# A change to a kernel

A Trainium2 kernel in Tile. Each change is traced through the code before it is run; then its result is given, and at the end why.

## The inputs

From the reference program:

~~~python
D_MODEL = 1024
BATCH = 1
SEQ = 256
DEPTH = 2
GRID_W = 64
CTX_LEN = 256
HEAD_DIM = 64
N_HEADS = D_MODEL // 128
N_KV_HEADS = N_HEADS // 4
GQA_GROUP = N_HEADS // N_KV_HEADS
ATTN_WIDTH = N_HEADS * HEAD_DIM
KV_WIDTH = N_KV_HEADS * HEAD_DIM
WINDOW = 128
BLOCK = 128
ROPE_THETA = 10000.0
HYENA_ORDER = 2
HYENA_WIDTH = D_MODEL // 4
SHORT_CONV = 3
FILTER_BANDS = 16
FILTER_EMB = 2 * FILTER_BANDS + 1
FILTER_HIDDEN = 64
DECAY_TARGET = 1e-2
FAST_DECAY_PCT = 0.3
SLOW_DECAY_PCT = 1.5
FNET_WIDTH = D_MODEL // 4
FNET_GROUPS = 4
FNET_GROUP_DIM = FNET_WIDTH // FNET_GROUPS
N_BRANCHES = 3
Q_END = ATTN_WIDTH
K_END = Q_END + KV_WIDTH
V_END = K_END + KV_WIDTH
HY_END = V_END + (HYENA_ORDER + 1) * HYENA_WIDTH
FN_END = HY_END + FNET_WIDTH
IN_WIDTH = FN_END + N_BRANCHES * D_MODEL
D_FF = 256 * ((8 * D_MODEL // 3 + 255) // 256)
N_EXPERTS = 8
TOP_K = 2
EPS = 1e-6
kernel_name = "hybrid_dit_swa_hyena_fnet_moe"
~~~

The reference program's inputs, by name, type and shape:

~~~text
x: float32 [1, 256, 1024]
c: float32 [1, 1024]
ctx: float32 [1, 256, 1024]
c_ctx: float32 [1024]
w_ada: float32 [2, 1024, 6144]
b_ada: float32 [2, 6144]
norm1_g: float32 [2, 1024]
norm2_g: float32 [2, 1024]
w_in: float32 [2, 1024, 4864]
q_norm_g: float32 [2, 64]
k_norm_g: float32 [2, 64]
attn_sink: float32 [2, 8]
hy_conv_w: float32 [2, 3, 1, 768]
hy_conv_b: float32 [2, 768]
hy_filt_w1: float32 [2, 33, 64]
hy_filt_b1: float32 [2, 64]
hy_filt_freq1: float32 [2, 64]
hy_filt_w2: float32 [2, 64, 64]
hy_filt_b2: float32 [2, 64]
hy_filt_freq2: float32 [2, 64]
hy_filt_w3: float32 [2, 64, 1024]
hy_bias: float32 [2, 2, 256]
w_proj_attn: float32 [2, 512, 1024]
w_proj_hyena: float32 [2, 256, 1024]
w_proj_fnet: float32 [2, 256, 1024]
w_out: float32 [2, 1024, 1024]
ffn_w_gate: float32 [1, 1024, 2816]
ffn_w_up: float32 [1, 1024, 2816]
ffn_w_down: float32 [1, 2816, 1024]
moe_router: float32 [1, 1024, 8]
moe_w_gate: float32 [1, 8, 1024, 2816]
moe_w_up: float32 [1, 8, 1024, 2816]
moe_w_down: float32 [1, 8, 2816, 1024]
~~~

## The kernel

This version passes the check below. Parts that the changes do not touch are left out, as marked.

~~~python
import math
from contextlib import ExitStack, contextmanager
import numpy as np
import concourse.bass as bass
import concourse.tile as tile
from concourse import mybir
F32 = mybir.dt.float32
F32R = mybir.dt.float32r
BF16 = mybir.dt.bfloat16
I32 = mybir.dt.int32
AF = mybir.ActivationFunctionType
OP = mybir.AluOpType
AX = mybir.AxisListType
D = 1024
KD = D // 128
L = 256
NH, NKV, HD = 8, 2, 64
HW = 256
E = 8
FF = 2816
NFG = FF // 256
NFK = FF // 128
EPS = 1e-6
TWO_PI = 2.0 * math.pi
MAGIC = 12582912.0
C1 = 6.28125
C2 = float(np.float32(np.round((TWO_PI - C1) * 2.0 ** 21) / 2.0 ** 21))
C3 = float(np.float32(TWO_PI - C1 - C2))
PI_LO = 3.1415925
NEG = -1e30
CAP = 128
NW = 54
NKEPT = 8
# ... lines 34 to 39 stand in the diff
    def __init__(self, b, parts):
        self.b, self.parts = b, parts
        self.items, self.chains = [], []
        self.before = None
        self.count = 0
        self.live = 0
        self.last = None
    def item(self, chunks, mms, evac, same=False):
        if same:
            ch = self.last
        else:
            ch = [dict(src=c, get=None, users=0) for c in chunks]
        for c in ch:
            c["users"] += 1
        self.last = ch
        self.items.append((ch, mms, evac))
    def keep(self, src):
        c = dict(src=src, get=None, users=1)
        self.items.append(([c], [], lambda ps: self.b.ready.append(c["get"])))
    def tick(self):
# ... lines 60 to 62 left out
        for c in list(self.chains):
            if next(c, self) is self:
                self.chains.remove(c)
    def load(self, c):
        c["get"] = self.b.chunk(*c["src"])
        self.live += 1
    def ahead(self):
        for ch, _, _ in self.items:
            for c in ch:
                if c["get"] is None:
                    if self.live >= 3:
                        return
                    self.load(c)
    def go(self):
        self.ahead()
        while self.items:
            ch, mms, evac = self.items[0]
            for c in ch:
                if c["get"] is None:
                    self.load(c)
            ps = self.b.mm() if mms else None
            for i, mm in enumerate(mms):
# ... lines 85 to 87 left out
            self.items.pop(0)
# ... lines 89 to 96 left out
class Builder:
# ... lines 98 to 100 left out
    def pool(self, name, bufs=1, **kw):
        return self.es.enter_context(self.tc.tile_pool(name=name, bufs=bufs, **kw))
    def W(self, dt=F32, name="w"):
        return self.work.tile([128, 512], dt, name=name, tag="w")
    def X(self, dt=F32):
        return self.xp.tile([128, 512], dt, name="x", tag="x", bufs=8)
    def V(self, dt=F32):
# ... lines 108 to 113 left out
        return self.spare.pop(dt)
    def mm(self):
        return self.psum.tile([128, 512], F32, name="mm", tag="mm", bufs=3)
    def ax(self):
        return self.psum.tile([128, 512], F32, name="ax", tag="ax", bufs=4)
    def copy(self, out, in_):
        self.nc.scalar.activation(out, in_, AF.Copy)
# ... lines 121 to 132 left out
    def ring(self):
        if self.extra:
            self.turn += 1
        raw, hl = (self.stream, 4), (self.stream, 3)
        if self.extra:
            if self.turn % (4 + XRAW) < XRAW:
                raw = self.extra, XRAW
            if self.turn % (3 + XHL) < XHL:
                hl = self.extra, XHL
        return raw, hl
    def raw(self):
        return self.stream.tile([128, 1024], F32, name="raw", tag="raw", bufs=4)
    def next(self, src, nk):
        return self.ready.pop(0) if self.ready else self.chunk(src, nk)
    def chunk(self, src, nk, cols=512):
        n = nk * cols
        (rp, nraw), (pool, nhl) = self.ring()
        raw = rp.tile([128, 1024], F32, name="raw", tag="raw", bufs=nraw)
        dma = self.dma = self.nc.sync.dma_start(raw[:, :n], src)
        if self.last_dma is not None:
            self.order(dma, self.last_dma)
        hi = pool.tile([128, 1024], F32R, name="whi", tag="whi", bufs=nhl)
        lo = pool.tile([128, 1024], F32R, name="wlo", tag="wlo", bufs=nhl)
        for c in range(0, n, 1024):
            e = min(n, c + 1024)
            self.split(raw[:, c:e], hi[:, c:e], lo[:, c:e])
        def get(k, c0, c1):
            s = slice(k * cols + c0, k * cols + c1)
            return hi[:, s], lo[:, s]
        return get
# ... lines 163 to 224 stand in the diff
        def step(k, x):
# ... lines 226 to 235 stand in the diff
                raw = [r[:, 0:512], r[:, 512:1024]]
            for j in (2 * x, 2 * x + 1):
                nc.tensor.matmul(st["ps"][32 * j:32 * j + 32, :], self.cs[:, k, :],
                                 raw[j % 2], start=(k == 0), stop=(k == KD - 1),
                                 tile_position=(0, 32 * j), skip_group_check=True)
            if x == 0:
                return
            if k == KD - 1:
                sb = self.W()
                self.copy(sb, st["ps"])
                pt = self.ax()
                for i in range(4):
                    nc.tensor.transpose(pt[:, i * 128:(i + 1) * 128], sb[:, i * 128:(i + 1) * 128], self.ident)
                m = self.mod[l]
                v4 = pt.rearrange("p (i j c) -> p j i c", i=4, j=4)
                for v in range(2):
                    o = m[:, v, 16 * g:16 * g + 16].rearrange("p (j i) -> p j i", j=4)
                    b = self.bada[:, l, 16 * g:16 * g + 16].rearrange("p (j i) -> p j i", j=4)
                    nc.vector.tensor_tensor(o, v4[:, :, :, v], b, OP.add)
                if g in (0, 2):
                    i, c0 = (0, 8) if g == 0 else (1, 32)
                    for v in range(2):
                        nc.vector.scalar_tensor_tensor(self.A[l][i][:, v, :], m[:, v, c0:c0 + 8], 1.0,
                                                       self.vec[:, l, 8 * i:8 * i + 8], OP.add, OP.mult)
        return [lambda k=k, x=x: step(k, x) for k in range(KD) for x in range(2)]
    def sumsq_add(self, k, c):
        nc = self.nc
        if k == 0:
            nc.scalar.activation(self.acc[:, c], self.xT[k][:, c], AF.Square)
            return
        sq = self.W()
        nc.scalar.activation(sq[:, c], self.xT[k][:, c], AF.Square)
        nc.gpsimd.tensor_tensor(self.acc[:, c], self.acc[:, c], sq[:, c], OP.add)
# ... lines 269 to 272 left out
    def new_h(self, cols):
        self.h = ([self.V(F32R) for _ in range(KD)], [self.V(F32R) for _ in range(KD)])
        self.hctx = self.h
        if self.packed and cols > 256:
            self.hctx = ([self.V(F32R) for _ in range(KD)], [self.V(F32R) for _ in range(KD)])
    def rstd_steps(self, half, out):
        nc = self.nc
        c0 = 256 * half
        def first():
            ps = self.ax()
            for j in range(2):
                nc.tensor.matmul(ps[:, j:j + 1], self.acc[:, c0 + j * 128:c0 + (j + 1) * 128], self.ones[:, 0:1],
                                 start=True, stop=True)
            v = self.small.tile([128, 8], F32, name="var", tag="var", bufs=2)
            nc.vector.tensor_scalar(v[:, :2], ps[:, :2], 1.0 / D, EPS, OP.mult, OP.add)
            out.append(self.rsqrt(v, 2))
        def second():
            y = out.pop()
            out.append(self.ax())
            for j in range(2):
                nc.tensor.transpose(out[0][:, j * 128:(j + 1) * 128], y[:, j:j + 1].to_broadcast([128, 128]), self.ident)
# ... lines 294 to 303 left out
    def prenorm(self, half):
        bc = self.rstd(half)
        for k in range(KD):
            if not half:
                self.xr.append(self.W())
            c = slice(256 * half, 256 * half + 256)
            self.nc.vector.tensor_tensor(self.xr[k][:, c], self.xT[k][:, c], bc[:, :256], OP.mult)
    def modulate(self, l, i, half, k, f):
        nc = self.nc
        hi, lo = self.hslices(half)[k]
        sh = 0 if i == 0 else 24
        A, b = self.A[l][i][:, half, k:k + 1], self.mod[l][:, half, sh + k:sh + k + 1]
        nc.scalar.activation(hi, f, AF.Identity, bias=b, scale=A)
        nc.vector.tensor_scalar(f, f, A, b, OP.mult, OP.add)
        return lo, f, hi.bitcast(F32), OP.subtract
    def scaled(self, l, i, half, k):
        t = self.V()[:, :256]
        self.nc.scalar.activation(t, self.xT[k][:, 256 * half:256 * half + 256], AF.Copy, scale=self.A[l][i][:, half, k:k + 1])
        self.xs[half][k] = t
    def norm_steps(self, l, i, half):
        nc = self.nc
        out, late = [], []
        sh = 0 if i == 0 else 24
        def tile(k):
            t = self.xs[half][k]
            nc.vector.tensor_tensor(t, t, out[0][:, :256], OP.mult)
            hi, lo = self.hslices(half)[k]
            b = self.mod[l][:, half, sh + k:sh + k + 1]
            nc.scalar.activation(hi, t, AF.Identity, bias=b)
            late.append((lo, t, b, hi.bitcast(F32), OP.add, OP.subtract))
            while len(late) > (k < KD - 1):
                nc.vector.scalar_tensor_tensor(*late.pop(0))
        return self.rstd_steps(half, out) + [lambda k=k: tile(k) for k in range(KD)]
    def norm(self, l, i, halves):
        for half in halves:
# ... lines 339 to 347 left out
    def group_K(self, chunks, rhs, cols, evac, pool, ntile=4, hooks={}):
        ps = [pool() for _ in range(ntile)]
        tot = sum(c[1] for c in chunks)
        k0 = 0
        for ci, (src, nk) in enumerate(chunks):
            get = self.next(src, nk)
# ... lines 354 to 358 left out
            for t, k in order:
                kk = k0 + k
# ... lines 361 to 363 left out
            k0 += nk
# ... lines 365 to 370 left out
    def kept(self, srcs, room=None):
        w = []
        for ap in srcs:
            raw = self.raw()
            self.nc.sync.dma_start(raw[:, :512], ap)
            hi, lo = (room.pop(), room.pop()) if room else (self.W(F32R), self.W(F32R))
            self.split(raw[:, :512], hi, lo)
            w.append((hi, lo))
        return w
    def group_R(self, w, rhs, halves, evac, hooks={}):
        n = len(w)
        for half in range(halves):
            c = slice(256 * half, 256 * half + 256)
            ps = [self.any() for _ in range(4)]
# ... lines 385 to 392 left out
    def any(self):
        self.flip = not self.flip
        return self.mm() if self.flip else self.ax()
# ... lines 396 to 400 left out
    def in_order(self):
        bb = self.nc.cur_bb.bb
        n = len(bb.instructions)
        yield
        last = {}
        for i in bb.instructions[n:]:
            e = last.get(i.engine)
            if e is not None:
                self.tc.add_manual_dep(i, e.name, mybir.DependencyInfo(
                    mybir.DependencyClass.NoSync, mybir.DependencyReason.DATA), reason="order")
            last[i.engine] = i
    def fill(self, n):
        for _ in range(n):
            if self.filler:
                self.filler.pop(0)()
    def filter_mlp(self):
        nc, a = self.nc, self.a
        w, sc = self.filt, self.fsc
        ps = self.ax()
        nc.tensor.matmul(ps[:, 0:256], w[0:64, 0:128], w[0:64, 256:512], start=True, stop=True)
        u = self.W()
        h = self.W()
        h2 = self.cp.tile([128, 256], F32, name="h2T")
        def sine(out, src, b, f):
            t, n, u_ = u[:, 0:256], u[:, 256:512], h[:, 256:512]
            nc.vector.tensor_scalar(u_, src, b, f, OP.add, OP.mult)
            nc.vector.tensor_scalar(t, u_, 1.0 / TWO_PI, MAGIC, OP.mult, OP.add)
            nc.vector.tensor_scalar(n, t, -MAGIC, None, OP.add)
            nc.vector.scalar_tensor_tensor(t, n, -C1, u_, OP.mult, OP.add)
            nc.vector.scalar_tensor_tensor(u_, n, -C2, t, OP.mult, OP.add)
            nc.vector.scalar_tensor_tensor(t, n, -C3, u_, OP.mult, OP.add)
# ... lines 432 to 437 stand in the diff
        self.h2T = h2
    def big(self, dt):
        return self.bigp.tile([128, 2048], dt, name="big", tag="big", bufs=2)
    def mid(self):
        return self.bigp.tile([128, 1024], F32R, name="mid", tag="mid", bufs=2)
    def load_split(self, name, cols, q, big=False, new=None, room=None):
        new = new or self.W
        if big:
            t = self.big(F32R)
            room = t[:, :cols], t[:, 1024:1024 + cols]
        parts = []
        for c in range(0, cols, 512):
            e = min(512, cols - c)
            r = self.W()
            q.dma_start(r[:, :e], self.a[name][:, c:c + e])
            h, l = (x[:, c:c + e] for x in room) if room else (new(F32R)[:, :e], new(F32R)[:, :e])
            self.split(r[:, :e], h, l)
            parts.append((h, l))
        def get(c0, c1):
# ... lines 457 to 477 stand in the diff
            for d in range(2):
                ps = self.ax()
                nc.tensor.matmul(ps, self.h2T[64 * l:64 * l + 64, tt * 128:(tt + 1) * 128],
                                 w3[d][64 * l:64 * l + 64, :], start=True, stop=True)
                t = self.W()
                nc.vector.tensor_tensor(t.rearrange("p (o c) -> p o c", o=2), ps.rearrange("p (o c) -> p o c", o=2),
                                        dec[:, None, tt * 256:tt * 256 + 256].to_broadcast([128, 2, 256]), OP.mult)
                if d == 1 and tt == 0:
                    nc.vector.memset(t[0:1, :], 0.0)
                h.append(t)
                ab = self.W()
                nc.scalar.activation(ab, t, AF.Abs)
                if acc is None:
                    acc = ab
                else:
                    nc.gpsimd.tensor_tensor(acc, acc, ab, OP.add)
            yield
            for op, lst in ((OP.add, S), (OP.subtract, Df)):
                r = self.W()
                nc.vector.tensor_tensor(r, h[0], h[1], op)
# ... lines 498 to 506 stand in the diff
            for tt in range(2):
                f = Fm(tt, fc) if fc >= 0 else F2(256 * tt - 128 * (fc + 1), 256 * tt - 128 * fc)
                self.mm3(ps, f, src[tt], start=(tt == 0), stop=(tt == 1))
            nc.vector.tensor_tensor(tabs[i], ps, rinv, OP.mult)
            if wb:
                nc.gpsimd.tensor_tensor(tabs[i], tabs[i], bias, OP.add)
            if l == 1:
                nc.gpsimd.dma_start(self.tabd[i], tabs[i])
            yield
    def short_conv(self, l, m, ps, S):
        nc = self.nc
        pad = self.work.tile([128, 520], F32, name="pad", tag="pad", bufs=2)
        p3 = pad[:, :516].rearrange("p (s t) -> p s t", s=2)[:, :S, :]
        nc.gpsimd.memset(p3[:, :, 0:1], 0.0)
        nc.gpsimd.memset(p3[:, :, 257:258], 0.0)
        self.copy(p3[:, :, 1:257], ps[:, :256 * S].rearrange("p (s t) -> p s t", s=S))
        o = self.V()
        o3 = o[:, :256 * S].rearrange("p (s t) -> p s t", s=S)
        v = self.vec[:, l]
        w = [v[:, 16 + 3 * m + j:17 + 3 * m + j] for j in range(3)]
        nc.scalar.activation(o3, p3[:, :, 0:256], AF.Identity, bias=v[:, 34 + m:35 + m], scale=w[0])
        nc.vector.scalar_tensor_tensor(o3, p3[:, :, 1:257], w[1], o3, OP.mult, OP.add)
        nc.vector.scalar_tensor_tensor(o3, p3[:, :, 2:258], w[2], o3, OP.mult, OP.add)
        return o
    def to_rows(self, src, S):
        out = []
        for tt in range(2):
            ps = self.ax()
            for s in range(S):
                for ct in range(2):
                    c = 256 * s + 128 * ct
                    self.nc.tensor.transpose(ps[:, c:c + 128], src[ct][:, 256 * s + 128 * tt:256 * s + 128 * tt + 128],
                                             self.ident)
            out.append(ps)
        return out
    def long_conv(self, z, tabs, o, S, Fm):
# ... lines 543 to 547 left out
        def tb(i):
            return tabs[i][:, None, 256 * o:256 * o + 256].to_broadcast([128, S, 256])
        def forward(p):
            ps = [self.ax(), self.ax()]
            for q in range(2):
                for tt in range(2):
                    self.mm3(ps[q][:, :n], Fm(tt, 128 * p + 256 * q), (z[tt][0][:, :n], z[tt][1][:, :n]),
                             start=(tt == 0), stop=(tt == 1))
            return ps
        def times(p, ps):
# ... lines 558 to 560 left out
            for q, a, b, op in ((0, ta, tbm, OP.subtract), (1, tbm, td, OP.add)):
# ... lines 562 to 565 left out
                out.append(t)
            return out
        def finish(p, ts):
            for q, t in enumerate(ts):
# ... lines 570 to 581 left out
    def gated(self, forward, gates, n):
        out, ps, ts = [], [], []
        for i in range(4):
            if i < 2:
                ps.append(forward(i))
            if 0 < i < 3:
                t = self.V()
                self.nc.vector.tensor_tensor(t[:, :n], ps[i - 1][:, :n], gates[i - 1][:, :n], OP.mult)
                ts.append(t)
            if i > 1:
                out.append(self.halves(ts[i - 2], n))
            yield
        return out
    def hyena(self, l, gts, z, S, Fm, IF, tabs, out):
# ... lines 596 to 599 left out
        for ps in pz:
            hi, lo = self.V(F32R), self.V(F32R)
            self.split(ps[:, :n], hi[:, :n], lo[:, :n])
            zr.append((hi, lo))
# ... lines 604 to 609 left out
        for ps in pg:
            r = self.V()
            self.copy(r[:, :n], ps[:, :n])
            g1r.append(r)
        Y = yield from self.long_conv(zr, tabs, 0, S, Fm)
        def inverse1(tt):
            ps = self.ax()
# ... lines 617 to 621 left out
        Y = yield from self.long_conv(z1, tabs, 1, S, Fm)
        def inverse2(ct):
            ps = self.ax()
            for s in range(S):
                c = 256 * s + 128 * ct
# ... lines 627 to 633 left out
    def fnet(self, u, S, CB, CL, out):
        hi, lo = [[self.V(F32R) for _ in range(2)] for _ in range(2)]
        last = None
        for i in range(S):
            pv = []
            for tt in range(2):
                ps = self.ax()
                j = 128 * (2 * i + tt)
                for ct in range(2):
                    self.mm3(ps[:, 256 * ct:256 * ct + 256], (u[ct][0][:, j:j + 128], u[ct][1][:, j:j + 128]),
                             CB(0, 256), start=True, stop=True)
                pv.append(ps)
# ... lines 646 to 649 left out
            for ps in pv:
                vh, vl = self.W(F32R), self.W(F32R)
                self.split(ps, vh, vl)
                V.append((vh, vl))
            yield
            ps = self.ax()
            for ct in range(2):
                for tt in range(2):
                    v = V[tt]
                    for q in range(2):
                        c = 256 * ct + 128 * q
                        self.mm3(ps[:, 256 * ct:256 * ct + 256], (v[0][:, c:c + 128], v[1][:, c:c + 128]),
                                 CL(512 * tt + 256 * q, 512 * tt + 256 * q + 256),
                                 start=(tt == 0 and q == 0), stop=(tt == 1 and q == 1))
            def last(ps=ps, d=slice(256 * i, 256 * i + 256)):
                for ct in range(2):
                    self.split(ps[:, 256 * ct:256 * ct + 256], hi[ct][:, d], lo[ct][:, d])
            yield
        last()
        out += list(zip(hi, lo))
        yield
    def rope_tables(self, l):
        nc = self.nc
        T = self.small.tile([128, 2, 2, 2, HD], F32, name="ropet", tag="ropet", bufs=1)
        G = self.small.tile([128, 2, HD], F32, name="gsc", tag="gsc", bufs=1)
        nc.vector.tensor_scalar(G[:, 0], self.gqk[:, l, 0], HD ** -0.5, None, OP.mult)
        nc.vector.tensor_copy(G[:, 1], self.gqk[:, l, 1])
        for qk in range(2):
            g = G[:, qk]
            for tt in range(2):
                nc.vector.tensor_tensor(T[:, qk, tt, 0, :], self.rope[:, tt, 0, :], g, OP.mult)
                gv = g.rearrange("p (a h i) -> p a h i", a=2, h=2)
                tv = T[:, qk, tt, 1, :].rearrange("p (a h i) -> p a h i", a=2, h=2)
                rv = self.rope[:, tt, 1, :].rearrange("p (a h i) -> p a h i", a=2, h=2)
# ... lines 684 to 686 left out
    def head_norm(self, q):
        nc = self.nc
        sq = self.W()
        nc.scalar.activation(sq, q, AF.Square)
        ss = self.small.tile([128, 8], F32, name="ss", tag="ss", bufs=4)
        nc.vector.reduce_sum(ss, sq.rearrange("p (h d) -> p h d", d=HD), axis=AX.X)
        nc.vector.tensor_scalar(ss, ss, 1.0 / HD, EPS, OP.mult, OP.add)
        r = self.rsqrt(ss, 8)
        yield
        q3 = q.rearrange("p (h d) -> p h d", d=HD)
        nc.vector.tensor_tensor(q3, q3, r[:, :, None].to_broadcast([128, 8, HD]), OP.mult)
# ... lines 698 to 707 left out
    def queries(self, g, j0, q, tabs, QT):
        nc = self.nc
        T, G = tabs
        sq = yield from self.head_norm(q)
# ... lines 712 to 737 left out
    def keys(self, kall, tabs, KT):
        nc = self.nc
        T, G = tabs
        sq = yield from self.head_norm(kall)
        of = self.W()
# ... lines 743 to 768 left out
    def attend(self, l, j, g, hp, kts, QT, KT, VV, oT):
# ... lines 770 to 772 left out
        k0 = kts[0] * 128
# ... lines 774 to 853 left out
    def mixers(self, l):
# ... lines 855 to 865 left out
        def Fm(tt, c):
# ... lines 867 to 878 left out
        self.last_dma = None
# ... lines 880 to 882 left out
        for _ in self.rest:
# ... lines 884 to 887 left out
        def tile(src, evac):
            def mm(ps, get, ks):
                for k in ks:
                    self.mm3(ps[:, :n], get[0](k, 0, 128), (hh[k][:, :n], hl[k][:, :n]), start=(k == 0), stop=(k == 7))
            run.item([(src, KD, 128)], [lambda ps, get: mm(ps, get, range(4)), lambda ps, get: mm(ps, get, range(4, 8))], evac)
# ... lines 893 to 902 left out
        tabs = self.rope_tables(l)
# ... lines 904 to 927 left out
        raw = []
# ... lines 929 to 987 left out
        steps = [(j, g, hp) for j in range(nq) for g in range(2) for hp in range(2)]
# ... lines 989 to 999 left out
        run.before = launch
# ... lines 1001 to 1012 left out
        run.before = None
# ... lines 1014 to 1020 left out
            t = self.small.tile([128, 8], F32, name="var", tag="var", bufs=2)
# ... lines 1022 to 1031 left out
    def out0(self, m):
# ... lines 1033 to 1038 left out
        self.xT = xo
# ... lines 1040 to 1056 left out
        steps = self.norm_steps(0, 1, 0)
# ... lines 1058 to 1087 left out
    def ffn(self):
# ... lines 1089 to 1132 left out
        steps = self.norm_steps(1, 0, 0)
# ... lines 1134 to 1151 left out
    def out1(self, m, extra):
# ... lines 1153 to 1158 left out
        def update(d, ps):
            x = self.xT[d][:, :256]
            nc.vector.scalar_tensor_tensor(x, ps[:, :256], self.mod[1][:, 0, 16 + d:17 + d], x, OP.mult, OP.add)
            sq, xa = (self.xT[2 * (d % 4) + i][:, 256:512] for i in range(2))
            if d == 0:
                sq = self.acc[:, :256]
# ... lines 1165 to 1169 left out
        def flush():
            while todo:
                d, sq, xa = todo.pop(0)
# ... lines 1173 to 1187 left out
        def load(n):
            while len(gets) < min(n, len(srcs)):
                if len(gets) == 8:
                    self.extra, self.last_dma = extra, self.dma
                gets.append(self.next(srcs[len(gets)], 2))
# ... lines 1193 to 1210 left out
        v = self.small.tile([128, 8], F32, name="var", tag="var", bufs=2)
# ... lines 1212 to 1214 left out
        for tt in range(2):
# ... lines 1216 to 1238 left out
        nc.vector.tensor_scalar(self.posm, sel, -1e4, 1e4, OP.mult, OP.add)
        nc.vector.tensor_tensor(self.posm, self.posm, pp[:, 0:16].rearrange("p (t e) -> p t e", t=2), OP.add)
# ... lines 1241 to 1248 left out
        nc.vector.reduce_max(self.cnt[:, 0:1], pp[:, 16:24], axis=AX.X)
        self.lg, self.rk = lg, rk
        def more(d):
            if d == 5:
                self.ready.append(self.chunk(a["moe_gu"][0, (len(self.ready)) // 4, len(self.ready) % 4], 2))
        self.xe = self.slots([self.P[:, tt, 0:2, :] for tt in range(2)], 2, more)
    def places(self, e0):
        return self.nc.vector.tensor_tensor(self.P[:, :, e0:e0 + 2, :], self.iota[:, None, None, :].to_broadcast([128, 2, 2, 128]),
                                            self.posm[:, :, e0:e0 + 2, None].to_broadcast([128, 2, 2, 128]), OP.is_equal)
    def weigh(self):
# ... lines 1259 to 1262 left out
        for i in range(2):
            nc.vector.tensor_scalar(f[:, i], self.rk, float(i), None, OP.is_equal)
            nc.vector.tensor_tensor(f[:, 2], self.lg, f[:, i], OP.mult)
            nc.vector.reduce_sum(v[:, i, :], f[:, 2], axis=AX.X)
        nc.vector.tensor_tensor(v[:, 2, :], v[:, 1, :], v[:, 0, :], OP.subtract)
        self.order(nc.scalar.activation(v[:, 3, :], v[:, 2, :], AF.Exp), self.tail[0])
        nc.vector.tensor_scalar(v[:, 4, :], v[:, 3, :], 1.0, None, OP.add)
        nc.vector.reciprocal(v[:, 5, :], v[:, 4, :])
        nc.vector.tensor_tensor(v[:, 4, :], v[:, 3, :], v[:, 5, :], OP.mult)
        for i in range(2):
            nc.vector.tensor_tensor(f[:, i], f[:, i], v[:, 5 - i, :, None].to_broadcast([128, 2, E]), OP.mult)
        nc.vector.tensor_tensor(f[:, 2], f[:, 0], f[:, 1], OP.add)
# ... lines 1275 to 1277 left out
    def slots(self, P, ne, then=None):
# ... lines 1279 to 1282 left out
        for d in range(KD):
            if d % 3 == 0:
                pss = [self.any() if then else self.ax() for _ in range(min(3, KD - d))]
                for y in range(2):
                    for i, ps in enumerate(pss):
# ... lines 1288 to 1292 left out
            hi, lo = (self.moe1.tile([128, 256], F32R, name="xe", tag="xe", bufs=16) for _ in range(2))
            sh = self.mod[1][:, 0, 24 + d:25 + d]
            up = nc.scalar.activation(hi[:, :n], ps[:, :n], AF.Identity, bias=sh)
            self.tail = up, nc.vector.scalar_tensor_tensor(lo[:, :n], ps[:, :n], sh, hi[:, :n].bitcast(F32), OP.add, OP.subtract)
            xe[0].append(hi)
            xe[1].append(lo)
# ... lines 1299 to 1301 left out
    def scatter_side(self, P, comb):
        nc = self.nc
        PT = self.moe.tile([128, 256], F32R, name="PT", tag="PT", bufs=2)
        w = self.moe.tile([128, 1], F32, name="wsl", tag="wsl", bufs=2)
        ps = self.ax()
        for tt in range(2):
            nc.tensor.matmul(ps[:, 128 * tt:128 * tt + 128], P[tt], self.identr, start=True, stop=True)
        for tt in range(2):
            for y in range(2):
                nc.tensor.matmul(ps[:, 256:258], P[tt], comb(y, tt), start=(tt == 0 and y == 0), stop=(tt == 1 and y == 1))
        self.copy(PT, ps[:, 0:256])
        nc.vector.tensor_copy(w, ps[:, 256:257])
        return PT, w
    def expert(self, gu, dn, xe, off, PT, w, then=None, last=False):
        nc = self.nc
        aT = self.moe.tile([128, NFK, 2, 128], F32R, name="aT", tag="aT", bufs=1)
        for fg in range(NFG):
            ps = self.mm()
            for x in range(4):
                get = self.next(gu(fg, x), 2)
# ... lines 1322 to 1325 left out
            t = self.xT[fg % KD][:, 256:512]
            nc.scalar.activation(t, ps[:, 0:256], AF.Silu)
            nc.vector.tensor_tensor(t, t, ps[:, 256:512], OP.mult)
            pt = self.ax()
            for i in range(2):
                nc.tensor.transpose(pt[:, 128 * i:128 * i + 128], t[:, 128 * i:128 * i + 128], self.ident)
            p3 = pt[:, 0:256].rearrange("p (i c) -> p i c", i=2)
            self.split(p3, aT[:, 2 * fg:2 * fg + 2, 0, :], aT[:, 2 * fg:2 * fg + 2, 1, :])
        for gi in range(2):
# ... lines 1335 to 1342 left out
            hi = self.moe.tile([128, 512], F32R, name="ye", tag="ye", bufs=2)
            lo = self.moe.tile([128, 512], F32R, name="yel", tag="ye", bufs=2)
            nc.scalar.activation(hi, ps, AF.Copy, scale=w)
            nc.vector.scalar_tensor_tensor(lo, ps, w, hi.bitcast(F32), OP.mult, OP.subtract)
            for q in range(4):
                d = 4 * gi + q
                po = self.ax()
                for y, t in enumerate((hi, lo)):
                    nc.tensor.matmul(po[:, :256], t[:, 128 * q:128 * q + 128], PT,
                                     start=(y == 0), stop=(y == 1))
                nc.vector.scalar_tensor_tensor(self.xT[d][:, 0:256], po[:, 0:256], self.mod[1][:, 0, 40 + d:41 + d],
                                               self.xT[d][:, 0:256], OP.mult, OP.add)
                if last:
                    nc.sync.dma_start(self.a["out"][:, d, :], self.xT[d][:, 0:256])
    def experts(self):
# ... lines 1358 to 1361 left out
        for e0 in range(0, E, 2):
# ... lines 1363 to 1365 left out
            for e in (e0, e0 + 1):
                def then():
                    xe[:] = gather(e + 1)
                PT, w = self.scatter_side([self.P[:, tt, e, :] for tt in range(2)],
                                          lambda y, tt: self.comb[:, y, tt, e:e + 1].to_broadcast([128, 2]))
                self.expert(lambda fg, x: a["moe_gu"][e, fg, x], lambda gi, k: a["moe_d"][e, gi, :, k:k + 2, :],
                            xe, 128 * (e - e0), PT, w, then if e % 2 and e + 1 < E else None, e == E - 1)
    def overflow(self):
        nc, a, tc = self.nc, self.a, self.tc
        n = nc.values_load(self.cnti[0:1, 0:1], min_val=0, max_val=256)
        with tc.If(n > CAP):
            with tc.For_i(0, E, 1) as e:
                pe = self.moe.tile([128, 2], F32, name="pe", tag="pe", bufs=1)
                ce = self.moe.tile([128, 2, 2, 2], F32R, name="ce", tag="ce", bufs=1)
                P = []
                for tt in range(2):
                    nc.vector.tensor_copy(pe[:, tt:tt + 1], self.posm[:, tt, bass.ds(e, 1)])
                    for y in range(2):
                        nc.vector.tensor_copy(ce[:, y, tt, :], self.comb[:, y, tt, bass.ds(e, 1)].bitcast(F32).to_broadcast([128, 2]))
                    p = self.moe.tile([128, 128], F32R, name="Pe", tag="Pe", bufs=2)
                    nc.vector.tensor_scalar(p, self.iota, float(CAP), pe[:, tt:tt + 1], OP.add, OP.is_equal)
                    P.append(p)
# ... lines 1388 to 1392 left out
            for d in range(KD):
                nc.sync.dma_start(a["out"][:, d, :], self.xT[d][:, 0:256])
    def run(self):
        nc, a, tc = self.nc, self.a, self.tc
        with self.es:
            self.cp = self.pool("cp")
            self.small = self.pool("small", bufs=2)
# ... lines 1400 to 1404 left out
            self.xs = [[None] * KD for _ in range(2)]
            self.last_dma = None
            self.packed, self.spare = False, {}
            self.main()
    def main(self):
        nc, a, tc = self.nc, self.a, self.tc
        sbuf = lambda name, bufs=1, **kw: tc.tile_pool(name=name, bufs=bufs, **kw)
        self.flip = False
        self.xp = self.pool("xp")
        dram = self.pool("dram", space=bass.MemoryType.DRAM)
        self.tabd = [dram.tile([128, 512], F32, name=f"tabd{i}") for i in range(5)]
        with sbuf("bigp", side="right") as self.bigp:
            m = self.layers(sbuf)
            self.moe1 = self.pool("moe1")
            extra = self.pool("extra")
            with self.in_order():
                self.out1(m, extra)
# ... lines 1422 to 1465 stand in the diff
            for g in range(3):
                self.filler += self.ada_steps(1, g)
            self.ffn()
            return self.mixers(1)
def _tables():
    f = np.float32
    cst = np.zeros((128, 512), f)
    cst[:, 0:128] = np.eye(128)
    cst[:, 128:256] = np.triu(np.ones((128, 128)), 1)
    cst[:, 256:384] = 1.0
    cst[:, 384:512] = np.arange(128)[None, :]
    i, j = np.arange(128)[:, None], np.arange(128)[None, :]
    mask = np.zeros((128, 2, 128), f)
    mask[:, 0, :] = np.where(j > i, NEG, 0.0)
    mask[:, 1, :] = np.where(j < i, NEG, 0.0)
    low8 = np.broadcast_to(np.tril(np.ones((8, 8), f), -1)[None], (128, 8, 8)).copy()
# ... lines 1482 to 1486 left out
    rope = np.zeros((L, 2, 2, 2, 16))
    rope[:, 0] = co[:, :, None, :]
    rope[:, 1, :, 0] = -si
    rope[:, 1, :, 1] = si
    rope = rope.reshape(2, 128, 2, 64).transpose(1, 0, 2, 3).astype(f)
# ... lines 1492 to 1494 left out
    ny = np.where(t % 2 == 0, 1.0, -1.0)
    F = np.zeros((L, 6, 128))
    F[:, 0], F[:, 1] = c[:, :128], c[:, 128:]
    F[:, 2], F[:, 3] = s[:, :128], s[:, 128:]
    F[:, 4], F[:, 5] = s[:, :128], c[:, :128]
    F[:, 2, 0] = ny
    F[:, 4, 0] = 0.0
    F[:, 5, 0] = ny
    F = F.reshape(2, 128, 768).transpose(1, 0, 2).astype(f)
    Fm = F[:, :, :512].reshape(128, 1024)
    F2 = F[:, :, 512:].reshape(128, 512)
# ... lines 1506 to 1527 left out
    decay = np.exp((-lin * deltas).astype(f).astype(np.float64)).astype(f)
    decay = decay.reshape(2, 128, 256).transpose(1, 0, 2).reshape(128, 512)
    return dict(cst=cst, mask=mask, low8=low8, rope=rope, Fm=Fm, F2=F2, IF=IFm, CB=CB, CL=CL, decay=decay), zt
# ... lines 1531 to 1541 left out
def host(inp):
# ... lines 1543 to 1545 left out
    o["xT"] = np.concatenate([inp["x"][0].T, inp["ctx"][0].T], 1).reshape(8, 128, 512).transpose(1, 0, 2)
    o["cT"] = np.stack([_cols(inp["c"][0], 8), _cols(inp["c_ctx"], 8)], -1)
    o["w_ada"] = inp["w_ada"].reshape(2, 8, 128, 3, 2048).transpose(0, 3, 1, 2, 4)
    o["b_ada"] = np.stack([_cols(inp["b_ada"][l], 48) for l in range(2)], 1)
    vec = np.zeros((128, 2, 40), f)
    for l in range(2):
        vec[:, l, 0:8] = _cols(inp["norm1_g"][l], 8)
        vec[:, l, 8:16] = _cols(inp["norm2_g"][l], 8)
        vec[:, l, 16:34] = inp["hy_conv_w"][l, :, 0, :].reshape(3, 6, 128).transpose(2, 1, 0).reshape(128, 18)
        vec[:, l, 34:40] = _cols(inp["hy_conv_b"][l], 6)
    o["vec"] = vec
    for n in ("attn_sink", "q_norm_g", "k_norm_g"):
# ... lines 1558 to 1560 left out
    for l in range(2):
# ... lines 1562 to 1564 left out
        for i, n in enumerate(("hy_filt_b1", "hy_filt_freq1", "hy_filt_b2", "hy_filt_freq2")):
# ... lines 1566 to 1568 left out
    o["filt_w3"] = inp["hy_filt_w3"].reshape(128, 1024)
    o["hy_bias"] = inp["hy_bias"].reshape(2, 512)
# ... lines 1571 to 1578 left out
    pa = inp["w_proj_attn"].reshape(2, NKV, 4, HD, D).transpose(0, 2, 1, 3, 4).reshape(2, NH * HD, D)
# ... lines 1580 to 1593 left out
    o["router"] = inp["moe_router"][0].reshape(8, 128, 8).transpose(1, 0, 2).reshape(128, 64)
# ... lines 1595 to 1609 left out
~~~

## The check

Each version is built for the chip and then run in the instruction-level simulator with its race detector on. The run must end, and the outputs must be finite and agree with the reference within bounds. A version can fail by a data race, a semaphore race, a deadlock, NaN or inf, wrong values, a read of memory that it has not written, or a refusal by the build. The simulator fills memory that was never written with NaN and refuses most reads of bytes that still belong to an earlier tile. Tile gives a tile its slot at its first write; tiles of one tag take their slots in the order in which the code first writes them, while other ready work may be reordered; a deadlock over slots is found when the kernel is built.

## Change 1, to the kernel above

~~~diff
--- before.py
+++ after.py
@@ -34,6 +34,7 @@
 EVERY = 2, 1.75
 XRAW = 12
 AHEAD = 11
+PLAN = "01a01as01at0a1a0a1na0a0a1a0a0a1a01"
 XHL = 2
 IDC, LTC, ONE_C, IOC = 0, 128, 256, 384
 class Run:
@@ -163,62 +164,59 @@
     def constants(self):
         nc, a = self.nc, self.a
         cp = self.cp
-        ct = cp.tile([128, KD, 2], F32, name="cT")
-        nc.sync.dma_start(ct, a["cT"])
+        self.ct = cp.tile([128, KD, 2], F32, name="cT")
+        nc.sync.dma_start(self.ct, a["cT"])
         self.fsc = cp.tile([128, 4], F32, name="fsc")
         nc.sync.dma_start(self.fsc, a["filt_v"])
         self.filt = self.W()
         nc.sync.dma_start(self.filt, a["filt"])
         self.cst = cp.tile([128, 512], F32, name="cst")
-        nc.sync.dma_start(self.cst, a["cst"])
-        self.cs = cp.tile([128, KD, 32], F32, name="cs")
-        nc.vector.memset(self.cs, 0.0)
-        nc.scalar.activation(self.cs[:, :, 0:2], ct, AF.Silu)
         self.ident = self.cst[:, IDC:IDC + 128]
         self.ltri = self.cst[:, LTC:LTC + 128]
         self.ones = self.cst[:, ONE_C:ONE_C + 128]
         self.iota = self.cst[:, IOC:IOC + 128]
         self.mhalf = cp.tile([128, 8], F32, name="mhalf")
         nc.vector.memset(self.mhalf, -0.5)
+        self.cs = cp.tile([128, KD, 32], F32, name="cs")
+        nc.vector.memset(self.cs, 0.0)
+        nc.scalar.activation(self.cs[:, :, 0:2], self.ct, AF.Silu)
         self.acc = cp.tile([128, 512], F32, name="acc")
         self.mod = [cp.tile([128, 2, 48], F32, name=f"mod{l}") for l in range(2)]
         self.A = [[cp.tile([128, 2, KD], F32, name=f"A{l}{i}") for i in range(2)] for l in range(2)]
         self.vec = cp.tile([128, 2, 40], F32, name="vec")
-        nc.gpsimd.dma_start(self.vec, a["vec"])
         self.bada = cp.tile([128, 2, 48], F32, name="bada")
-        nc.gpsimd.dma_start(self.bada, a["b_ada"])
     def constants2(self):
         nc, a = self.nc, self.a
         cp = self.cp
+        dma = nc.sync.dma_start
         self.identr = cp.tile([128, 128], F32R, name="identr")
         self.copy(self.identr, self.ident)
         self.identb = cp.tile([128, 128], BF16, name="identb")
         self.copy(self.identb, self.ident)
+        self.gqk = cp.tile([128, 2, 2, HD], F32, name="gqk")
+        for i, n in enumerate(("q_norm_g", "k_norm_g")):
+            dma(self.gqk[:, :, i, :], a[n].rearrange("(o l) h -> o l h", o=1).to_broadcast([128, 2, HD]))
+        self.rope = cp.tile([128, 2, 2, HD], F32, name="rope")
+        dma(self.rope, a["rope"])
         mk = self.W()
-        nc.gpsimd.dma_start(mk[:, :256], a["mask"])
+        dma(mk[:, :256], a["mask"])
         self.maskb = cp.tile([128, 2, 128], BF16, name="maskb")
         self.copy(self.maskb, mk[:, :256].rearrange("p (t k) -> p t k", t=2))
         self.sink = cp.tile([128, 2, NH], F32, name="sink")
-        nc.gpsimd.dma_start(self.sink, a["attn_sink"].rearrange("(o l) h -> o l h", o=1).to_broadcast([128, 2, NH]))
-        self.gqk = cp.tile([128, 2, 2, HD], F32, name="gqk")
-        for i, n in enumerate(("q_norm_g", "k_norm_g")):
-            nc.gpsimd.dma_start(self.gqk[:, :, i, :], a[n].rearrange("(o l) h -> o l h", o=1).to_broadcast([128, 2, HD]))
+        dma(self.sink, a["attn_sink"].rearrange("(o l) h -> o l h", o=1).to_broadcast([128, 2, NH]))
         self.ltrib, self.onesb = (cp.tile([128, 128], BF16, name=f"tri{i}") for i in range(2))
         self.copy(self.ltrib, self.ltri)
         self.copy(self.onesb, self.ones)
         self.low8 = cp.tile([128, 8, 8], F32, name="low8")
-        nc.gpsimd.dma_start(self.low8, a["low8"])
+        dma(self.low8, a["low8"])
         self.wr = cp.tile([128, KD, E], F32, name="wr")
-        nc.gpsimd.dma_start(self.wr, a["router"])
-        self.rope = cp.tile([128, 2, 2, HD], F32, name="rope")
-        nc.gpsimd.dma_start(self.rope, a["rope"])
-    def load_x(self):
-        nc, a = self.nc, self.a
-        self.xT = []
-        for k in range(KD):
-            t = self.X()
-            nc.sync.dma_start(t, a["xT"][:, k, :])
-            self.xT.append(t)
+        dma(self.wr, a["router"])
+    def ada_load(self, k, x):
+        r = [self.W(), self.W()]
+        for j in range(2):
+            c = 1024 * x + 512 * j
+            self.nc.sync.dma_start(r[j], self.a["w_ada"][0, 0, k, :, c:c + 512])
+        self.wide.append(r)
     def ada_steps(self, l, g, wide=False):
         nc = self.nc
         st = {}
@@ -226,10 +224,7 @@
             if k == 0 and x == 0:
                 st["ps"] = self.psum.tile([128, 512], F32, name="ad", tag="ad", bufs=1)
             if wide:
-                raw = [self.W(), self.W()]
-                for j in range(2):
-                    c = 1024 * x + 512 * j
-                    self.last_dma = nc.sync.dma_start(raw[j], self.a["w_ada"][l, g, k, :, c:c + 512])
+                raw = self.wide.pop(0)
             else:
                 r = self.raw()
                 nc.sync.dma_start(r, self.a["w_ada"][l, g, k, :, 1024 * x:1024 * x + 1024])
@@ -432,6 +427,7 @@
             nc.vector.tensor_scalar(n, t, PI_LO, -PI_LO, OP.min, OP.max)
             nc.scalar.activation(out, n, AF.Sin)
         sine(h[:, 0:256], ps[:, 0:256], sc[:, 0:1], sc[:, 1:2])
+        yield
         ps2 = self.ax()
         nc.tensor.matmul(ps2[:, 0:256], w[:, 128:256], h[:, 0:256], start=True, stop=True)
         sine(h2, ps2[:, 0:256], sc[:, 2:3], sc[:, 3:4])
@@ -457,21 +453,9 @@
             i = c0 // 512
             return tuple(x[:, c0 - 512 * i:c1 - 512 * i] for x in parts[i])
         return get
-    def spec_loads(self):
-        nc, a = self.nc, self.a
-        dec = self.W()
-        w3 = [self.W(), self.W()]
-        for d in range(2):
-            nc.sync.dma_start(w3[d], a["filt_w3"][:, 512 * d:512 * d + 512])
-        nc.sync.dma_start(dec, a["decay"])
-        self.spec_in = []
-        for l in range(2):
-            bias = self.W()
-            nc.gpsimd.dma_start(bias, a["hy_bias"][l:l + 1, :].to_broadcast([128, 512]))
-            self.spec_in.append((w3, dec, bias))
     def spectrum(self, l, Fm, F2, tabs):
         nc, a = self.nc, self.a
-        w3, dec, bias = self.spec_in[l]
+        w3, dec, bias = self.w3, self.dec, self.bias[l]
         S, Df, acc = [], [], None
         for tt in range(2):
             h = []
@@ -498,9 +482,16 @@
                 lst.append(self.halves(r, 512))
             yield
         pn = self.ax()
-        nc.tensor.matmul(pn, self.ones, acc, start=True, stop=True)
+        for i in range(4):
+            nc.tensor.matmul(pn[:, i:i + 1], acc[:, 128 * i:128 * i + 128], self.ones[:, 0:1], start=True, stop=True)
+        v = self.small.tile([128, 8], F32, name="var", tag="var", bufs=2)
+        nc.vector.reciprocal(v[:, :4], pn[:, :4])
+        yield
+        pb = self.ax()
+        for i in range(4):
+            nc.tensor.transpose(pb[:, 128 * i:128 * i + 128], v[:, i:i + 1].to_broadcast([128, 128]), self.ident)
         rinv = self.W()
-        nc.vector.reciprocal(rinv, pn)
+        self.copy(rinv, pb)
         yield
         for i, (fc, src, wb) in enumerate(((0, S, 1), (128, S, 1), (-1, Df, 0), (384, Df, 0), (-2, S, 1))):
             ps = self.ax()
@@ -1422,44 +1413,89 @@
         with sbuf("moe") as self.moe:
             self.experts()
             self.overflow()
+    def startup(self):
+        nc, a = self.nc, self.a
+        dma = nc.sync.dma_start
+        self.constants()
+        self.wide, self.xT, self.xr = [], [], []
+        steps = self.ada_steps(0, 0, True)
+        where = iter([(k, x) for k in range(KD) for x in range(2)])
+        def load(n):
+            for _ in range(n):
+                self.ada_load(*next(where))
+        def load_x(n):
+            for _ in range(n):
+                self.xT.append(self.X())
+                dma(self.xT[-1], a["xT"][:, len(self.xT) - 1, :])
+        def ada(n):
+            for _ in range(n):
+                steps.pop(0)()
+        def squares(k0, k1):
+            for k in range(k0, k1):
+                sq = self.acc if k == 0 else self.W()
+                nc.scalar.activation(sq, self.xT[k], AF.Square)
+                if k:
+                    nc.gpsimd.tensor_tensor(self.acc, self.acc, sq, OP.add)
+        load(2)
+        self.w3 = [self.W(), self.W()]
+        for d in range(2):
+            dma(self.w3[d], a["filt_w3"][:, 512 * d:512 * d + 512])
+        self.dec = self.W()
+        dma(self.dec, a["decay"])
+        load_x(2)
+        load(2)
+        dma(self.cst, a["cst"])
+        F = [self.filter_mlp()]
+        next(F[0])
+        ada(2)
+        next(F[0], None)
+        ada(1)
+        self.fm = self.load_split("Fm", 1024, nc.sync, True)
+        load(2)
+        load_x(2)
+        F2 = self.load_split("F2", 512, nc.sync)
+        load(2)
+        load_x(4)
+        load(2)
+        dma(self.vec, a["vec"])
+        dma(self.bada, a["b_ada"])
+        self.bias = [self.W(), self.W()]
+        for l in range(2):
+            dma(self.bias[l], a["hy_bias"][l:l + 1, :].to_broadcast([128, 512]))
+        load(6)
+        fm = lambda tt, c: self.fm(512 * tt + c, 512 * tt + c + 128)
+        self.tabs = [[self.W(name="tab") for _ in range(5)], self.tabd]
+        tab1 = [self.W(name="tab") for _ in range(5)]
+        spec = [self.spectrum(0, fm, F2, self.tabs[0]), self.spectrum(1, fm, F2, tab1)]
+        self.rest = spec[1]
+        squares(0, 2)
+        for c in PLAN:
+            if c == "a":
+                ada(1)
+            elif c in "01":
+                next(spec[int(c)], None)
+            elif c == "s":
+                squares(2, 4)
+            elif c == "t":
+                squares(4, 8)
+            elif c == "n":
+                self.prenorm(0)
+                self.prenorm(1)
+        self.new_h(512)
+        late = None
+        for k in range(KD):
+            for half in range(2):
+                new = self.modulate(0, 0, half, k, self.xr[k][:, 256 * half:256 * half + 256])
+                if late:
+                    nc.vector.tensor_tensor(*late)
+                late = new
+        nc.vector.tensor_tensor(*late)
+        self.constants2()
     def layers(self, sbuf):
         nc, a = self.nc, self.a
         with sbuf("work", NW, side="right") as self.work:
-            self.constants()
-            self.load_x()
-            self.filter_mlp()
-            for k in range(KD):
-                sq = self.acc if k == 0 else self.W()
-                nc.scalar.activation(sq, self.xT[k], AF.Square)
-                if k:
-                    nc.vector.tensor_tensor(self.acc, self.acc, sq, OP.add)
-            self.new_h(512)
-            self.xr = []
-            self.prenorm(0)
-            self.prenorm(1)
-            self.spec_loads()
-            steps = self.ada_steps(0, 0, True)
-            for s in steps[:2]:
-                s()
-            self.fm = self.load_split("Fm", 1024, nc.sync, True)
-            F2 = self.load_split("F2", 512, nc.sync)
-            fm = lambda tt, c: self.fm(512 * tt + c, 512 * tt + c + 128)
-            self.tabs = [[self.W(name="tab") for _ in range(5)], self.tabd]
-            tab1 = [self.W(name="tab") for _ in range(5)]
-            spec0 = self.spectrum(0, fm, F2, self.tabs[0])
-            self.rest = self.spectrum(1, fm, F2, tab1)
-            for s in steps[2:]:
-                s()
-                next(spec0, None)
-            late = None
-            for k in range(KD):
-                for half in range(2):
-                    new = self.modulate(0, 0, half, k, self.xr[k][:, 256 * half:256 * half + 256])
-                    if late:
-                        nc.vector.tensor_tensor(*late)
-                    late = new
-            nc.vector.tensor_tensor(*late)
-            self.constants2()
+            with self.in_order():
+                self.startup()
             self.filler = self.ada_steps(0, 1) + self.ada_steps(0, 2)
             self.first(0)
             self.out0(self.mixers(0))
~~~

### Trace

1. Hunks in order.
- `PLAN`: a string that drives the new `startup`.
- `constants`: the `cst`, `vec` and `bada` DMAs leave; `ct` becomes `self.ct`.
- `constants2`: DMAs move from gpsimd to sync and are reordered. `load_x` is removed. `ada_load` fills two tag `w` tiles and appends them to `self.wide`.
- `ada_steps`: the wide path pops `self.wide`; the `self.last_dma` assignment goes.
- `filter_mlp` gains a `yield`.
- `spec_loads` is removed; `spectrum` reads `self.w3`, `self.dec`, `self.bias[l]`.
- `spectrum`: `rinv` is built from four one-column matmuls, a reciprocal into tag `var`, four transposes and a copy, with one more `yield`.
- `startup` replaces the head of `layers` and runs inside `in_order()`.

2. Counts. The loads are 2+2+2+2+2+6 = 16 pairs for 16 steps, and `load_x` 2+2+4 = 8. `PLAN` splits as 01a 01a s01a t0a 1a 0a 1na 0a 0a 1a 0a 0a 1a 01: 13 `a`, and 2+1+13 = 16. Loads and steps both walk k outer, x inner, so `pop(0)` returns the matching pair. `ada(2)` runs with 4 pairs loaded and `ada(1)` takes the third.

3. Spectrum progress. Yields per spectrum: 2 per tt (4), the new one (5), after `rinv` (6), five tables (7 to 11). Lines 498 to 506 agree: the printed `yield` after `lst.append` and after `rinv`. `PLAN` holds ten `0`: three in the first three groups, then t0a, 0a, 0a, 0a, 0a, 0a, and the last 01, which makes 3+6+1 = 10. It holds seven `1`: three, then 1a, 1na, 1a, 01.

4. Ten calls against eleven yields needs a recount from the string. "01a01as01at0a1a0a1na0a0a1a0a0a1a01" has 34 characters. Letters: 13 `a`, s, t, n make 16, which leaves 18 digits, not 17. By position: 0,1,a,0,1,a,s,0,1,a,t,0,a,1,a,0,a,1,n,a,0,a,0,a,1,a,0,a,0,a,1,a,0,1. Zeros stand at 1, 4, 8, 12, 16, 21, 23, 27, 29, 33, which is ten. Ones stand at 2, 5, 9, 14, 18, 25, 31, 34, which is eight, correcting step 3 (after the first three come 14, 18, 25, 31, 34). The `a` stand at 3, 6, 10, 13, 15, 17, 20, 22, 24, 26, 28, 30, 32, which is 13. The sum 10+8+13+3 = 34 holds.

5. `spec[0]` by hand. Call 1 ends at the `yield` after the `d` loop for tt=0, call 2 after the `S`/`Df` loop. Calls 3 and 4 do the same for tt=1. Call 5 ends after `reciprocal(v[:, :4], pn[:, :4])`. Call 6 ends after `self.copy(rinv, pb)`. Calls 7, 8, 9, 10 write `tabs[0]` to `tabs[3]`, one per `yield` at the end of the loop body. The fifth entry `(-2, S, 1)`, which writes `tabs[4]`, needs call 11.

6. Does anything else advance `spec[0]`? `spec` is a local of `startup`. Only `self.rest = spec[1]` survives, and `mixers` drains it with `for _ in self.rest`. Nothing keeps `spec[0]`, so `self.tabs[0][4]` is never written. In the passing code the kernel made 14 calls (`steps[2:]`) against 10 yields, which finished all five tables. The added `yield` raised the need from 10 to 11, and `PLAN` supplies 10.

7. Is `tabs[4]` read? `long_conv` has `tb(i)` returning `tabs[i][:, None, 256 * o:256 * o + 256]`, and `times(p, ps)` uses three tables `ta`, `tbm`, `td`. The index lines 558 to 560 are left out. The printed tables show the purpose: `F[:, 5] = c[:, :128]` with `F[:, 5, 0] = ny` is the variant for p=0, reached by `fc = -2` as `F2(256*tt+128, 256*tt+256)`. Five tables are allocated, computed and stored to `tabd`, which fits ta in {0, 1}, tbm in {2, 3} and td either 4 or 1. Layer 0's `hyena` therefore reads a tile that has no writer. Tile gives a slot at first write, so this tile has none from any write. Whether the builder rejects such a read, the Trainium skill does not say; the read is of unwritten memory either way.

8. Moved constant loads. `dma(self.cst, ...)` comes before `next(F[0])`; `filter_mlp` reads `filt` and `fsc`, loaded in `constants`. `self.ident` is first read in call 6 or in `load_split`, both after that DMA. `vec` and `bada` are loaded before `PLAN`, and their first reader is the k=7, x=1 step at position 32. `dec`, `w3` and `bias` precede the first `next(spec)`. The second `next(F[0], None)` runs to `self.h2T = h2` before any spectrum call.

9. Squares and norm. `squares(0, 2)`, `s` (2 to 4) and `t` (4 to 8, position 11) finish `acc` before `n` at position 19. The adds move to gpsimd with SBUF operands only, `acc` and `sq`, which that engine can reach. `modulate` follows position 32, where `A[0][0]` and `mod[0]` are written.

10. New `rinv`. `acc[:, 128*i:128*i+128]` as lhsT with `ones[:, 0:1]` gives column sums in partition order in `pn[:, i]`. Each matmul is a single group with `start=True`; the Trainium skill page "PSUM — Partial Sum Buffer" states that this clears bits, not data, so columns 0 to 3 stay intact. The reciprocal reads only those four. Transposing `v[:, i:i+1]` broadcast gives `pb[p, 128*i+c] = v[c, i]`, the same value as before, over all 512 columns. Tag `var` has 2 slots: `spec[0]` writes at position 16 and reads at 21, `spec[1]` writes at 18, so both are taken at `n` (19)?

11. Recount of that: `spec[1]` call 5 is position 18 (ones at 2, 5, 9, 14, 18), and `spec[0]` call 5 is position 16. Both `v` tiles are live at position 19, where `prenorm` reaches `rstd`, and `first` writes a third `var` tile with `bufs=2` by `nc.vector.tensor_scalar(v[:, :2], ...)`. That write needs the slot of the position-16 tile, freed only by the transposes at position 21 on TensorE. Lines 294 to 303 are left out, but `second` places transposes of `y` (from `rsqrt(v, 2)`) on TensorE at position 19. `in_order` chains each TensorE instruction to the one traced before it, so the position-21 transposes follow them. The cycle: vector write of `v` waits for a slot, the slot waits for position-21 transposes, these wait for the position-19 transposes, which wait for `y`, which waits for `v`. The other slot frees at position 25, later still.

12. Tag `w` has 54 slots and 32 ada tiles plus tables press on it under the same chains; the total cannot be formed from the printed lines.

13. Weighing. The slot cycle on `var` is found at build, before any simulation, and rests on `rstd` running the printed `rstd_steps`. The unwritten `tabs[0][4]` of steps 5 to 7 would be met only later. The forecast is a deadlock at build.

Verdict before the run: it deadlocks (chance of passing: 3 in 100).

### Result

The version deadlocked.

~~~text
DeadlockException: Deadlock detected!
Tile pad_937 (needed by I-938, InstMemset from kernel.py::511) is waiting for a slot of tag 'pad' (without tag= or offset=, a tile's tag is its name) of pool 'work' (bufs=2); all of that tag's slots are held by pad_752, pad_766.
Tile whi_722 (needed by I-724, InstActivation from kernel.py::123) is waiting for a slot of tag 'whi' (without tag= or offset=, a tile's tag is its name) of pool 'stream' (bufs=3); all of that tag's slots are held by whi_632, whi_662, whi_692.
Tile raw_945 (needed by I-946, InstDMACopy from kernel.py::152) is waiting for a slot of tag 'raw' (without tag= or offset=, a tile's tag is its name) of pool 'stream' (bufs=4); all of that tag's slots are held by raw_720, raw_850, raw_856, raw_862.
Tile gsc_7617 (needed by I-7618, InstTensorScalarPtr from kernel.py::666) is waiting for a slot of tag 'gsc' (without tag= or offset=, a tile's tag is its name) of pool 'small' (bufs=1); all of that tag's slots are held by gsc_830.
Tile var_407 (needed by I-408, InstTensorScalarPtr from kernel.py::282) is waiting for a slot of tag 'var' (without tag= or offset=, a tile's tag is its name) of pool 'small' (bufs=2); all of that tag's slots are held by var_393, var_402.
If the tiles on a line above must be live at the same time, raise bufs= for their tag or give some of them another tag.
  line 1641, in kernel: with tile.TileContext(nc, schedule_with_timeline_sim=True) as tc:
~~~

## Trying a fix

Steps 10 and 11 found it: var_393 and var_402 are the two spectra's `v` tiles, and var_407, at line 282, is `first` in `prenorm`. The spectra's reciprocals need their own tag. Steps 5 and 6 found the missing eleventh `0` in `PLAN`, mended too.

~~~diff
--- before.py
+++ after.py
@@ -35,5 +35,5 @@
 XRAW = 12
 AHEAD = 11
-PLAN = "01a01as01at0a1a0a1na0a0a1a0a0a1a01"
+PLAN = "01a01as01at0a1a0a1na0a0a1a0a0a1a001"
 XHL = 2
 IDC, LTC, ONE_C, IOC = 0, 128, 256, 384
@@ -485,5 +485,5 @@
         for i in range(4):
             nc.tensor.matmul(pn[:, i:i + 1], acc[:, 128 * i:128 * i + 128], self.ones[:, 0:1], start=True, stop=True)
-        v = self.small.tile([128, 8], F32, name="var", tag="var", bufs=2)
+        v = self.small.tile([128, 8], F32, name="rnorm", tag="rnorm", bufs=2)
         nc.vector.reciprocal(v[:, :4], pn[:, :4])
         yield
~~~

Each spectrum writes one `rnorm` tile, so two slots hold both across `n`, and `prenorm` finds `var` free. The eleventh call writes `tabs[0][4]`. The new tag adds 64 bytes per partition, and the last table takes one more `w` slot after the `ada` pairs have gone. By the printed lines tag `w` stays under 54, though `V`, `halves` and `rsqrt` are left out. A slot shortage hidden there, or in `mixers`, is the main risk. Chance of passing: 77 in 100.

The patched version passed the check.

The run confirms that the two edits together pass the check, though the patched version was not run on a chip. It does not prove either edit alone, nor that the lost `tabs[0][4]` would have failed. That `var_407` belongs to `prenorm` rests on the left-out `rstd`, and the count of tag `w` on other left-out lines. The new tag cures the slot cycle, adds no order, and gives up only 64 bytes per partition.

## Why change 1 failed

The rule comes from the code and the message: two slots, and releases ordered behind the waiter. In the original kernel `spectrum` took no `var` tile, and the head of `layers` was not inside `in_order()`. The `pad`, `whi`, `raw` and `gsc` lines are likely later work stuck behind the cycle.

The second fault, which no run showed alone, has its own rule: a generator must be called once for each `yield` that stands before the last work still needed, and once more to run that work.

On a chip. The build stops while the instructions are being ordered, so no program exists and nothing reaches a chip.

The trace in hindsight. Step 11 decided it, with the right cause.

Step 3, "It holds seven `1`", is false: there are eight, as step 4 corrects. Step 8, "first read in call 6 or in `load_split`", misses the transposes in `second` at position 19, before call 6 at 21; the printed `load_split` does not name `self.ident`.

Step 11 assumed that the left-out `rstd` runs `rstd_steps`; the waiting tile fits that. Step 7 inferred the read of `tabs[4]` from left-out lines; that fault was mended in the patched version but never run alone. Step 12 left tag `w` open: the message names no tile of it, and the patched version passed with the loads where the change put them.

To carry over. When a change adds a tile of a tag with few slots that stays live across a `yield`, and the generators are interleaved under a forced per-engine order, list the write and last-read position of every tile of that tag. Check that no new tile needs a slot whose releasing reader is ordered behind work that depends on the new tile.
